# A change to a kernel

A Trainium2 kernel in Tile for eight cores. Each change is traced through the code before it is run; then its result is given, and at the end why.

## The inputs

From the reference program:

~~~python
D_MODEL = 1024
BATCH = 1
SEQ = 512
DEPTH = 2
CHUNK = 64
N_EVEN = (DEPTH + 1) // 2
N_ODD = DEPTH // 2
RMS_EPS = 1e-6
ROPE_THETA = 10000.0
DN_HEADS = 4
DN_DK = 128
DN_DV = 128
DN_CONV = 4
DN_QK = DN_HEADS * DN_DK
DN_V = DN_HEADS * DN_DV
DIFF_HEADS = 4
DIFF_HD = 64
DIFF_QK = DIFF_HEADS * 2 * DIFF_HD
DIFF_V = DIFF_HEADS * 2 * DIFF_HD
Q_BLOCK = 128
IN0_SPLITS = (3 * DN_QK if DN_QK == DN_V else 2 * DN_QK + DN_V, DN_HEADS, DN_HEADS, DN_V, DIFF_QK, DIFF_QK, DIFF_V)
IN0_WIDTH = sum(IN0_SPLITS)
MIX0_OUT = DN_V + DIFF_V
CA_HEADS = 16
CA_HD = D_MODEL // CA_HEADS
CA_LEFT_CHUNKS = 8
REL_CLIP = 256
D_FF = 2816
FFN_CONV = 3
kernel_name = "hybrid_deltanet_diffattn_chunkband_convffn"
_drawn_inputs = setup_float32
def setup_float32(seed: int = 0) -> dict:
    key = jax.random.key(0)
    ks = iter(jax.random.split(key, 40))
    def nrm(shape, scale):
        return jax.random.normal(next(ks), shape, jnp.float32) * scale
    def gain(shape):
        return 1.0 + nrm(shape, 0.02)
    dt = jnp.exp(jax.random.uniform(next(ks), (N_EVEN, DN_HEADS), jnp.float32, math.log(1e-3), math.log(1e-1)))
    return {
        "x": nrm((BATCH, SEQ, D_MODEL), 1.0),
        "even_norm_mix": gain((N_EVEN, D_MODEL)),
        "even_w_in": nrm((N_EVEN, D_MODEL, IN0_WIDTH), D_MODEL ** -0.5),
        "even_dn_conv": nrm((N_EVEN, DN_CONV, 2 * DN_QK + DN_V), DN_CONV ** -0.5),
        "even_dn_A_log": jnp.log(jax.random.uniform(next(ks), (N_EVEN, DN_HEADS), jnp.float32, 1.0, 16.0)),
        "even_dn_dt_bias": dt + jnp.log(-jnp.expm1(-dt)),
        "even_dn_norm": gain((N_EVEN, DN_DV)),
        "even_diff_lambda": nrm((N_EVEN, 4, DIFF_HD), 0.1),
        "even_diff_subln": gain((N_EVEN, 2 * DIFF_HD)),
        "even_w_out": nrm((N_EVEN, MIX0_OUT, D_MODEL), MIX0_OUT ** -0.5),
        "odd_norm_mix": gain((N_ODD, D_MODEL)),
        "odd_w_qkv": nrm((N_ODD, D_MODEL, 3 * CA_HEADS * CA_HD), D_MODEL ** -0.5),
        "odd_rel_bias": nrm((N_ODD, CA_HEADS, 2 * REL_CLIP + 1), 0.2),
        "odd_w_out": nrm((N_ODD, CA_HEADS * CA_HD, D_MODEL), (CA_HEADS * CA_HD) ** -0.5),
        "ffn_norm": gain((DEPTH, D_MODEL)),
        "ffn_w_in": nrm((DEPTH, D_MODEL, 2 * D_FF), D_MODEL ** -0.5),
        "ffn_conv_w": nrm((DEPTH, FFN_CONV, D_FF), FFN_CONV ** -0.5),
        "ffn_conv_b": nrm((DEPTH, D_FF), 0.01),
        "ffn_w_out": nrm((DEPTH, D_FF, D_MODEL), D_FF ** -0.5),
        "final_norm": gain((D_MODEL,)),
    }
def setup_float32(seed=0):
    import zlib
    import numpy as np
    out = dict(_drawn_inputs(seed))
    spreads = {}
    factors = {'even_dn_norm': 6.875,
     'even_diff_subln': 4.756,
     'odd_norm_mix': 8.0,
     'odd_rel_bias': 3.428,
     'ffn_norm': 3.089,
     'ffn_conv_b': 8.0,
     'final_norm': 2.828}
    for name, (base, spread) in spreads.items():
        noise = np.random.default_rng([zlib.crc32(name.encode()), seed]).standard_normal(out[name].shape)
        drawn = base * np.exp(spread * noise) if base else spread * noise
        out[name] = __import__('jax').numpy.asarray(drawn.astype(out[name].dtype))
    for name, factor in factors.items():
        out[name] = (out[name] * factor).astype(out[name].dtype)
    return out
def setup_inputs():
    return {k: jnp.asarray(v).astype(jnp.bfloat16) for k, v in setup_float32(0).items()}
~~~

## The kernel

This version passes the check below. Parts that the changes do not touch are left out, as marked.

~~~python
import contextlib
import math
import numpy as np
import ml_dtypes
import concourse.bass as bass
from concourse import mybir
ALLC = ("core_a", "core_b", "hbm")
# ... lines 8 to 13 stand in the diff
AX = mybir.AxisListType
EPS = 1e-6
NEG = -1.0e30
GROUPS = [list(range(8))]
NP = 2
T = 512 // NP
TT = T // 128
KC = (128, 128, 96)
LAM_INIT = 0.8 - 0.6 * math.exp(-0.3 * 0)
def input_shard_spec():
    return {
        "even_w_out": (None, None, ALLC),
        "odd_w_out": (None, None, ALLC),
        "odd_rel_bias": (None, ALLC, None),
        "odd_norm_mix": (None, ALLC),
        "ffn_norm": (None, ALLC),
        "final_norm": (ALLC,),
        "ffn_conv_w": (None, None, ALLC),
        "ffn_conv_b": (None, ALLC),
        "ffn_w_out": (None, ALLC, None),
    }
CB = {}
def _consts():
    eye = np.eye(128, dtype=np.float32)
    parts = [("ident", eye), ("ones", np.ones((128, 128), np.float32))]
    j = np.arange(128)[:, None]
    i = np.arange(128)[None, :]
    same = (j // 64) == (i // 64)
    parts.append(("flip", eye[::-1].copy()))
    rot = np.zeros((128, 128), np.float32)
    for m in range(128):
        if (m % 64) < 32:
            rot[m + 32, m] = -1.0
        else:
            rot[m - 32, m] = 1.0
    parts.append(("rot", rot))
    parts.append(("strict", (same & (j < i)).astype(np.float32)))
    parts.append(("tri", (same & (j <= i)).astype(np.float32)))
    parts.append(("d4", ((j // 4 == i // 4) & (j < i)).astype(np.float32)))
    for b in (4, 8, 16, 32):
        parts.append((f"lv{b}", ((j // (2 * b) == i // (2 * b)) & (j % (2 * b) < b) & (i % (2 * b) >= b)).astype(np.float32)))
    parts.append(("amask", np.where((j < 64) & (i >= 64), NEG, 0.0).astype(np.float32)))
    o = 0
    for n, a in parts:
        CB[n] = (o, a.shape[1])
        o += a.shape[1]
    return np.concatenate([a for _, a in parts], axis=1).astype(ml_dtypes.bfloat16)
def _rope():
    inv = 1.0 / (10000.0 ** (np.arange(0, 64, 2, dtype=np.float32) / 64.0))
    ang = inv[np.arange(128) % 32][:, None] * np.arange(512, dtype=np.float32)[None, :]
    return np.concatenate([np.cos(ang), np.sin(ang)], axis=1).astype(np.float16)
def kernel(tc, ins, outs):
# ... lines 66 to 69 left out
    with (
        tc.sbuf_pool(name="sb", bufs=1) as sb,
        tc.sbuf_pool(name="wk", bufs=2) as wk,
        tc.psum_pool(name="pp", bufs=8) as pp,
        contextlib.ExitStack() as ctxs,
    ):
        _body(tc, nc, ins, out, cdram, cb_np.shape[1], sb, wk, pp, ctxs)
def _body(tc, nc, ins, out, cdram, CN, sb, wk, pp, ctxs):
    V, S, G, PE = nc.vector, nc.scalar, nc.gpsimd, nc.tensor
# ... lines 79 to 81 left out
    def ps(shape=(128, 512), dt=F32):
        return pp.tile(list(shape), dt, name="ps", tag="ps")
    cb = sb.tile([128, CN], BF, name="cb")
    S.dma_start(out=cb[:, 0:256], in_=cdram[:, 0:256])
    def C(n, a=0, b=None):
        o, w = CB[n]
        return cb[:, o + a : o + (w if b is None else b)]
    cs = z0.tile([128, 1024], HF, name="cs")
    csd = nc.inline_tensor(_rope(), name="kcs")
    x_sb = [z0.tile([128, 1024], BF, name=f"x{t}") for t in range(4)]
# ... lines 92 to 96 left out
    for j in range(3):
        w = z0.tile([128, 8, 128], BF, name=f"w0_{j}")
        nc.sync.dma_start(out=w[:], in_=wv0[:, :, bass.ds(woff + j * 512, 128)])
        W0.append(w)
    h4 = pid % 4
    wg = z0.tile([128, 8, 128], BF, name="w0_g")
    wab = z0.tile([128, 8, 64], BF, name="wab")
# ... lines 104 to 107 left out
    rows = z0.tile([64, 128], BF, name="rows")
    V.memset(rows[:], 0.0)
    S.dma_start(out=rows[0:8, :], in_=ins["even_norm_mix"][0].rearrange("(a p) -> a p", p=128))
    S.dma_start(out=rows[8:10, :], in_=ins["ffn_norm"][:, :])
    S.dma_start(out=rows[10:11, :], in_=ins["odd_norm_mix"][:, :])
    S.dma_start(out=rows[11:12, :], in_=ins["final_norm"][:].unsqueeze(0))
    S.dma_start(out=rows[12:13, :], in_=ins["even_dn_norm"][:, :])
    S.dma_start(out=rows[13:14, :], in_=ins["even_diff_subln"][:, :])
    for j in range(3):
        nc.sync.dma_start(out=rows[14 + 4 * j : 18 + 4 * j, :], in_=ins["even_dn_conv"][0][:, bass.ds(h4 * 128 + 512 * j, 128)])
    R_CW, R_CB = 26, 44
    for m, kc in enumerate(KC):
        S.dma_start(out=rows[R_CW + 6 * m : R_CW + 6 * m + 6, 0:kc], in_=ins["ffn_conv_w"].rearrange("l k c -> (l k) c")[:, m * 128 : m * 128 + kc])
        S.dma_start(out=rows[R_CB + 2 * m : R_CB + 2 * m + 2, 0:kc], in_=ins["ffn_conv_b"][:, m * 128 : m * 128 + kc])
    S.dma_start(out=cb[:, 256:CN], in_=cdram[:, 256:CN])
    S.dma_start(out=cs[:], in_=csd[:, :])
    alog = z0.tile([128, 2], BF, name="alog")
    nc.sync.dma_start(out=alog[:, 0:1], in_=ins["even_dn_A_log"][0:1, bass.ds(h4, 1)].to_broadcast([128, 1]))
    nc.sync.dma_start(out=alog[:, 1:2], in_=ins["even_dn_dt_bias"][0:1, bass.ds(h4, 1)].to_broadcast([128, 1]))
    lamt = z0.tile([128, 256], BF, name="lamt")
    S.dma_start(out=lamt[:], in_=ins["even_diff_lambda"].rearrange("a b c -> a (b c)").to_broadcast([128, 256]))
    xo = z0.tile([128, 4, 128], BF, name="xo")
    nc.sync.dma_start(out=xo[:], in_=ins["x"][0].rearrange("(t p) d -> p t d", p=128)[:, :, bass.ds(pid * 128, 128)])
    wo0 = sb.tile([128, 8, 128], BF, name="wo0")
    nc.sync.dma_start(out=wo0[:], in_=ins["even_w_out"][0].rearrange("(kt p) c -> p kt c", p=128))
    WF, WD = [], []
    def load_ffn(l):
        w = sb.tile([128, 8, 2, 352], BF, name=f"wf{l}")
        src = ins["ffn_w_in"][l].rearrange("(kt p) c -> p kt c", p=128)
        for a in range(2):
            nc.sync.dma_start(out=w[:, :, a, :], in_=src[:, :, bass.ds(pid * 352 + a * 2816, 352)])
        d = sb.tile([128, 3, 1024], BF, name=f"wd{l}")
        nc.sync.dma_start(out=d[:, 0:2, :], in_=ins["ffn_w_out"][l][0:256].rearrange("(m p) c -> p m c", p=128))
        nc.sync.dma_start(out=d[0:96, 2, :], in_=ins["ffn_w_out"][l][256:352])
        WF.append(w)
        WD.append(d)
    load_ffn(0)
    W1 = []
    wv1 = ins["odd_w_qkv"][0].rearrange("(kt p) c -> p kt c", p=128)
    for j in range(3):
        w = sb.tile([128, 8, 128], BF, name=f"w1_{j}")
        nc.sync.dma_start(out=w[:], in_=wv1[:, :, bass.ds(pid * 128 + j * 1024, 128)])
        W1.append(w)
    scr = nc.dram_tensor("rbext", [2, 769], BF)
    nc.sync.dma_start(out=scr[:, 256:769], in_=ins["odd_rel_bias"][0])
    for h in range(2):
        nc.sync.dma_start(out=scr[h, 0:256].unsqueeze(1), in_=ins["odd_rel_bias"][0][h : h + 1, 0:1].to_broadcast([256, 1]))
    U = sb.tile([128, 2, 512], BF, name="U")
    for h in range(2):
        src = bass.AP(scr, h * 769 + 1, [[1, 128], [1, 512]])
        nc.sync.dma_start(out=U[:, h, :], in_=src)
    wo1 = sb.tile([128, 8, 128], BF, name="wo1")
    nc.sync.dma_start(out=wo1[:], in_=ins["odd_w_out"][0].rearrange("(kt p) c -> p kt c", p=128))
    load_ffn(1)
    ident = C("ident")
    idf = sb.tile([128, 128], F32, name="idf")
    V.tensor_copy(idf[:], ident)
    idh = sb.tile([128, 128], HF, name="idh")
    V.tensor_copy(idh[:], ident)
    onesf = sb.tile([128, 128], F32, name="onesf")
    V.memset(onesf[:], 1.0)
    pr = ps((128, 64), BF)
# ... lines 170 to 175 stand in the diff
        a = wk.tile([128, n], F32, name=name + "a", tag="nwa")
        y = wk.tile([128, n], F32, name=name + "y", tag="nwy")
        t = wk.tile([128, n], F32, name=name + "t", tag="nwt")
        V.tensor_scalar(a[:], v, scale, eps, op0=ALU.mult, op1=ALU.add)
        V.tensor_scalar(t[:].bitcast(I32), a[:].bitcast(I32), 1, None, op0=ALU.logical_shift_right)
        V.tensor_scalar(y[:].bitcast(I32), t[:].bitcast(I32), -1, 0x5F3759DF, op0=ALU.mult, op1=ALU.add)
        r = sb.tile([128, n], F32, name=name)
        for it in range(2):
            o = r if it == 1 else y
            V.tensor_tensor(t[:], y[:], y[:], op=ALU.mult)
            V.scalar_tensor_tensor(t[:], t[:], -0.5, a[:], op0=ALU.mult, op1=ALU.mult)
            V.scalar_tensor_tensor(o[:], t[:], 1.5, y[:], op0=ALU.add, op1=ALU.mult)
        return r
    def bcast(colt, n, o, psum=None):
        p_ = ps()
        for t in range(n):
            PE.matmul(p_[:, t * 128 : (t + 1) * 128], lhsT=colt[:, t : t + 1].to_broadcast([128, 128]), rhs=idf[:], start=True, stop=True)
        S.activation(o, p_[:, 0 : n * 128], AF.Copy)
    ssq = z0.tile([128, 4], F32, name="ssq")
    junk = z0.tile([128, 1024], BF, name="junk")
    for t in range(4):
        S.activation(junk[:], x_sb[t][:], AF.Square, accum_out=ssq[:, t : t + 1])
    xT = [z0.tile([128, 512], HF, name=f"xT{k}") for k in range(8)]
    for k in range(8):
        p_ = ps((128, 512), BF)
        for t in range(4):
            PE.transpose(p_[:, t * 128 : (t + 1) * 128], x_sb[t][:, k * 128 : (k + 1) * 128], ident)
        if k % 2 == 0:
            S.activation(xT[k][:], p_[:], AF.Copy, scale=col[:, k : k + 1])
        else:
            V.tensor_scalar(xT[k][:], p_[:], col[:, k : k + 1], None, op0=ALU.mult)
    r0 = newton(ssq[:], 4, 1.0 / 1024, EPS, "r0")
    rb0 = z0.tile([128, 512], F32, name="rb0")
    bcast(r0, 4, rb0[:])
    xres = []
    p_ = ps((128, 512), BF)
    for t in range(4):
        PE.transpose(p_[:, t * 128 : (t + 1) * 128], xo[:, t, :], ident)
    for p in range(NP):
        xr = sb.tile([128, T], F32, name=f"xr0_{p}")
        V.tensor_copy(xr[:], p_[:, p * T : (p + 1) * T])
        xres.append(xr)
    P0 = []
    for j in range(2):
        p_ = ps()
        for k in range(8):
            PE.matmul(p_[:], lhsT=W0[j][:, k, :], rhs=xT[k][:], start=(k == 0), stop=(k == 7))
        pre = z0.tile([128, 516], HF, name=f"pre{j}")
        V.memset(pre[:, 0:4], 0.0)
        V.tensor_tensor(pre[:, 4:516], p_[:], rb0[:], op=ALU.mult)
        P0.append(pre)
    oT = [sb.tile([128, T], HF, name=f"oT{p}") for p in range(NP)]
    def silu2(o, z, n=512):
        th = wk.tile([128, 512], HF, name="th", tag="th")
        S.activation(th[:, 0:n], z, AF.Tanh, scale=0.5)
        V.scalar_tensor_tensor(o, th[:, 0:n], 1.0, z, op0=ALU.add, op1=ALU.mult)
# ... lines 232 to 238 stand in the diff
        pre = z0.tile([128, 516], HF, name="pre2")
        V.memset(pre[:, 0:4], 0.0)
        V.tensor_tensor(pre[:, 4:516], p_[:], rb0[:], op=ALU.mult)
        P0.append(pre)
        pab = ps()
        for k in range(8):
            PE.matmul(pab[0:64, :], lhsT=wab[:, k, :], rhs=xT[k][:], start=(k == 0), stop=(k == 7))
        ab = z0.tile([64, 512], F32, name="ab")
        V.tensor_tensor(ab[:], pab[0:64, :], rb0[0:64, :], op=ALU.mult)
        z = z0.tile([1, 512], F32, name="z")
        e1 = z0.tile([1, 512], F32, name="e1")
        af = z0.tile([128, 2], F32, name="af")
        V.tensor_copy(af[:], alog[:])
        V.tensor_scalar(z[:], ab[0:1, :], af[0:1, 1:2], None, op0=ALU.add)
        S.activation(e1[:], z[:], AF.Abs)
        S.activation(e1[:], e1[:], AF.Exp, scale=-1.0)
        ea = z0.tile([1, 1], F32, name="ea")
        S.activation(ea[:], af[0:1, 0:1], AF.Exp)
        S.activation(e1[:], e1[:], AF.Ln, bias=1.0)
        V.scalar_tensor_tensor(z[:], z[:], 0.0, e1[:], op0=ALU.max, op1=ALU.add)
        V.tensor_scalar(z[:], z[:], ea[:], -1.0, op0=ALU.mult, op1=ALU.mult)
        rs = z0.tile([1, 512], F32, name="rs")
        G.memset(rs[:], 1.0)
        G.memset(rs[:].rearrange("p (c i) -> p c i", i=64)[:, :, 0:1], 0.0)
        gc = z0.tile([1, 512], F32, name="gc")
        V.tensor_tensor_scan(gc[:], rs[:], z[:], 0.0, op0=ALU.mult, op1=ALU.add)
        beta = z0.tile([64, 512], F32, name="beta")
        S.activation(beta[32:33, :], ab[32:33, :], AF.Tanh, scale=0.5)
        V.tensor_scalar(beta[32:33, :], beta[32:33, :], 1.0, 0.5, op0=ALU.add, op1=ALU.mult)
        pg = ps()
        PE.matmul(pg[:], lhsT=onesf[0:1, :], rhs=gc[:], start=True, stop=True)
        GB = z0.tile([128, 512], F32, name="GB")
        V.tensor_copy(GB[:], pg[:])
        pb = ps()
        PE.matmul(pb[:], lhsT=onesf[32:33, :], rhs=beta[32:33, :], start=True, stop=True)
        BB = z0.tile([128, 4, 128], HF, name="BB")
        V.tensor_tensor(BB[:], pb[:].rearrange("p (t i) -> p t i", t=4), C("strict").unsqueeze(1).to_broadcast([128, 4, 128]), op=ALU.mult)
        pc, pc2 = ps(), ps()
        for t in range(4):
            PE.matmul(pc[:, t : t + 1], lhsT=gc[:, t * 128 : (t + 1) * 128], rhs=onesf[0:1, 0:1], start=True, stop=True)
            PE.matmul(pc2[:, t : t + 1], lhsT=beta[32:33, t * 128 : (t + 1) * 128], rhs=onesf[32:33, 0:1], start=True, stop=True)
        gb = z0.tile([128, 8], F32, name="gb")
        V.tensor_copy(gb[:, 0:4], pc[:, 0:4])
        V.tensor_copy(gb[:, 4:8], pc2[:, 0:4])
        glc = z0.tile([128, 4], F32, name="glc")
        GBv = GB[:].rearrange("p (t c i) -> p t c i", t=4, c=2)
# ... lines 285 to 287 left out
        V.tensor_tensor(kdc[:], glc[:], gb[:, 0:4], op=ALU.subtract)
        S.activation(kdc[:], kdc[:], AF.Exp)
        bg = z0.tile([128, 4], F32, name="bg")
        S.activation(bg[:], gb[:, 0:4], AF.Exp)
        V.tensor_tensor(bg[:], bg[:], gb[:, 4:8], op=ALU.mult)
        hbt = sb.tile([128, 4], F32, name="hbt")
        V.tensor_scalar(hbt[:], gb[:, 4:8], 0.5, None, op0=ALU.mult)
        glb = z0.tile([128, 8], F32, name="glb")
        S.activation(glb[:], GB[:].rearrange("p (c i) -> p c i", i=64)[:, :, 63], AF.Exp)
        eg = z0.tile([128, 512], HF, name="eg")
        S.activation(eg[:], GB[:], AF.Exp)
        DT = z0.tile([128, 4, 128], F32, name="DT")
        for t in range(4):
            V.tensor_scalar(DT[:, t, :], GB[:, t * 128 : (t + 1) * 128], gb[:, t : t + 1], 0.0, op0=ALU.subtract, op1=ALU.min)
        S.activation(DT[:], DT[:], AF.Exp)
        y = []
        for j in range(3):
            pcv = ps()
            for a in range(4):
                PE.matmul(pcv[:], lhsT=dg[:, 4 * j + a, :], rhs=P0[j][:, 1 + a : 513 + a], start=(a == 0), stop=(a == 3))
            yj = z0.tile([128, 512], HF, name=f"y{j}")
            silu2(yj[:], pcv[:])
            y.append(yj)
        pn = ps()
        for j in range(2):
            sq = wk.tile([128, 512], BF, name="sq", tag="sq")
            S.activation(sq[:], y[j][:], AF.Square)
            for t in range(4):
                PE.matmul(pn[:, 4 * j + t : 4 * j + t + 1], lhsT=sq[:, t * 128 : (t + 1) * 128], rhs=C("ones", 0, 1), start=True, stop=True)
        rqk = newton(pn[:, 0:8], 8, 1.0, 4.0 * EPS, "rqk")
        V.tensor_scalar(rqk[:, 0:4], rqk[:, 0:4], 128.0**-0.5, None, op0=ALU.mult)
        qk = []
        for j in range(2):
            bct = wk.tile([128, 512], F32, name="bct", tag="bct")
# ... lines 322 to 324 left out
            qk.append(n_)
# ... lines 326 to 329 left out
        pv = ps((128, 512), HF)
        pk = ps((128, 512), HF)
        for t in range(4):
            PE.transpose(pv[:, t * 128 : (t + 1) * 128], y[2][:, t * 128 : (t + 1) * 128], idh[:])
            PE.transpose(pk[:, t * 128 : (t + 1) * 128], kT[:, t * 128 : (t + 1) * 128], idh[:])
        for t in range(4):
            sl = slice(t * 128, (t + 1) * 128)
            V.tensor_scalar(vb[:, t, :], pv[:, sl], hbt[:, t : t + 1], None, op0=ALU.mult)
            V.tensor_scalar(kbg[:, t, :], pk[:, sl], bg[:, t : t + 1], None, op0=ALU.mult)
            S.activation(kd[:, t, :], pk[:, sl], AF.Copy, scale=kdc[:, t : t + 1])
        pkk, pqk = ps(), ps()
        for t in range(4):
            sl = slice(t * 128, (t + 1) * 128)
# ... lines 343 to 345 left out
        bc4 = lambda a: a.unsqueeze(1).to_broadcast([128, 4, 128])
# ... lines 347 to 353 left out
        G.tensor_tensor(qkT[:], tmp2[:], bc4(C("tri")), op=ALU.mult)
        lev = []
        for b in (4, 8, 16, 32):
            m_ = z0.tile([128, 4, 128], HF, name=f"L{b}")
            G.tensor_tensor(m_[:], NT[:], bc4(C(f"lv{b}")), op=ALU.mult)
            lev.append(m_)
        DTr = z0.tile([128, 4, 128], HF, name="DTr")
        V.tensor_tensor(DTr[:], NT[:], bc4(C("d4")), op=ALU.mult)
        pD = ps((128, 512), HF)
        for t in range(4):
            PE.transpose(pD[:, t * 128 : (t + 1) * 128], DTr[:, t, :], idh[:])
        Dn = z0.tile([128, 4, 128], HF, name="Dn")
        S.activation(Dn[:], v4(pD[:]), AF.Copy)
        ImD = z0.tile([128, 4, 128], HF, name="ImD")
        ImDT = z0.tile([128, 4, 128], HF, name="ImDT")
        V.tensor_tensor(ImD[:], bc4(ident), v4(pD[:]), op=ALU.subtract)
        V.tensor_tensor(ImDT[:], bc4(ident), DTr[:], op=ALU.subtract)
# ... lines 371 to 374 left out
        S.activation(D2T[:], v4(pd2[:]), AF.Copy)
        px, pxt = ps(), ps()
        for t in range(4):
            sl = slice(t * 128, (t + 1) * 128)
            PE.matmul(px[:, sl], lhsT=D2T[:, t, :], rhs=ImD[:, t, :], start=True, stop=True)
            PE.matmul(pxt[:, sl], lhsT=ImD[:, t, :], rhs=D2T[:, t, :], start=True, stop=True)
        X = z0.tile([128, 4, 128], HF, name="X0")
        XT = z0.tile([128, 4, 128], HF, name="XT0")
        V.tensor_tensor(X[:], ImD[:], v4(px[:]), op=ALU.add)
        V.tensor_tensor(XT[:], ImDT[:], v4(pxt[:]), op=ALU.add)
        for n, L in enumerate(lev):
            pt = ps()
            for t in range(4):
                PE.matmul(pt[:, t * 128 : (t + 1) * 128], lhsT=L[:, t, :], rhs=X[:, t, :], start=True, stop=True)
            tn = z0.tile([128, 4, 128], HF, name=f"tn{n}")
            S.activation(tn[:], v4(pt[:]), AF.Copy)
# ... lines 391 to 394 left out
            for t in range(4):
                sl = slice(t * 128, (t + 1) * 128)
# ... lines 397 to 399 left out
            if not last:
                Xn = z0.tile([128, 4, 128], HF, name=f"X{n+1}")
                V.tensor_tensor(Xn[:], X[:], v4(px[:]), op=ALU.subtract)
                X = Xn
# ... lines 404 to 407 left out
        for t in range(4):
            sl = slice(t * 128, (t + 1) * 128)
# ... lines 410 to 414 left out
        S.activation(u[:], v4(pu[:]), AF.Copy)
        An = z0.tile([128, 8, 128], HF, name="An")
        for half in range(2):
            pA = ps()
            for c4 in range(4):
                t, o = c4, half * 64
                PE.matmul(pA[:, c4 * 128 : (c4 + 1) * 128], lhsT=w[o : o + 64, t, :], rhs=kd[o : o + 64, t, :], start=True, stop=True)
            S.activation(An[:].rearrange("p (t c) m -> p c t m", c=2)[:, half], v4(pA[:]), AF.Copy, scale=-1.0)
# ... lines 423 to 430 left out
        for t in range(4):
            po = ps((128, 128))
            for cc in range(2):
                c, o = 2 * t + cc, cc * 64
                PE.matmul(po[:, o : o + 64], lhsT=u[:, t, :], rhs=qkT[:, t, o : o + 64], start=True, stop=(Sp is None))
                if Sp is not None:
                    PE.matmul(po[:, o : o + 64], lhsT=Sp[:], rhs=Qp[:, c * 64 : c * 64 + 64], start=False, stop=True)
                if c < 7:
                    pS = ps((128, 128))
                    PE.matmul(pS[:], lhsT=kd[o : o + 64, t, :], rhs=u[o : o + 64, t, :], start=True, stop=(Sp is None))
                    if Sp is not None:
                        PE.matmul(pS[:], lhsT=An[:, c, :], rhs=Sp[:], start=False, stop=True)
                    Sn = z0.tile([128, 128], HF, name=f"S{c}")
                    if Sp is None:
                        V.tensor_copy(Sn[:], pS[:])
                    else:
                        V.scalar_tensor_tensor(Sn[:], Sp[:], glb[:, c : c + 1], pS[:], op0=ALU.mult, op1=ALU.add)
                    Sp = Sn
            ot = ofull[:, t * 128 : (t + 1) * 128]
            S.activation(ot, po[:], AF.Copy)
# ... lines 451 to 458 left out
        G.tensor_scalar(gw[:], col[:, 12:13], 0.5, None, op0=ALU.mult)
        for p in range(NP):
            finish(p, gw, gs)
    ofull = z0.tile([128, 512], F32, name="ofull")
    def finish(p, gcol, gate):
        sq = wk.tile([128, 512], BF, name="sq", tag="sq")
        of = ofull[:, p * T : (p + 1) * T]
        S.activation(sq[:, 0:T], of, AF.Square)
        pn = ps()
        for t in range(TT):
            PE.matmul(pn[:, t : t + 1], lhsT=sq[:, t * 128 : (t + 1) * 128], rhs=C("ones", 0, 1), start=True, stop=True)
        ro = newton(pn[:, 0:TT], TT, 1.0 / 128, EPS, f"ro{p}_{0 if gate is None else 1}")
        bct = wk.tile([128, 512], F32, name="bct", tag="bct")
        bcast(ro, TT, bct[:, 0:T])
        if gate is None:
            V.scalar_tensor_tensor(oT[p][:], of, gcol, bct[:, 0:T], op0=ALU.mult, op1=ALU.mult)
        else:
            t_ = wk.tile([128, 512], F32, name="fin", tag="fin")
            V.scalar_tensor_tensor(t_[:, 0:T], of, gcol[:], bct[:, 0:T], op0=ALU.mult, op1=ALU.mult)
            V.tensor_tensor(oT[p][:], t_[:, 0:T], gate[:, p * T : (p + 1) * T], op=ALU.mult)
    def diff():
        vt = z0.tile([128, 4, 128], HF, name="vt")
        p_ = ps()
# ... lines 482 to 487 left out
        for j in range(2):
            pr_ = ps()
            PE.matmul(pr_[:], lhsT=C("rot"), rhs=P0[j][:, 4:516], start=True, stop=True)
            a_ = wk.tile([128, 512], F32, name="ra", tag="ra")
            b_ = wk.tile([128, 512], F32, name="rb", tag="rb")
            V.scalar_tensor_tensor(a_[:], P0[j][:, 4:516], 0.125 if j == 0 else 1.0, cs[:, 0:512], op0=ALU.mult, op1=ALU.mult)
            V.scalar_tensor_tensor(b_[:], pr_[:], 0.125 if j == 0 else 1.0, cs[:, 512:1024], op0=ALU.mult, op1=ALU.mult)
            r_ = z0.tile([128, 512], HF, name=f"rope{j}")
            V.tensor_tensor(r_[:], a_[:], b_[:], op=ALU.add)
            rp.append(r_)
# ... lines 498 to 500 left out
        ls = z0.tile([128, 2], F32, name="ls")
        V.tensor_reduce(ls[:], lp[:], axis=AX.X, op=ALU.add)
        S.activation(ls[:], ls[:], AF.Exp)
        lam = z0.tile([128, 1], F32, name="lam")
        V.scalar_tensor_tensor(lam[:], ls[:, 0:1], LAM_INIT, ls[:, 1:2], op0=ALU.add, op1=ALU.subtract)
        sw = z0.tile([128, 1], F32, name="sw")
        V.tensor_scalar(sw[:], col[:, 13:14], 1.0 - LAM_INIT, None, op0=ALU.mult)
        for t in range(4):
            L = (t + 1) * 128
            Pm, rc = [], []
            for m in range(2):
                p_ = ps()
                PE.matmul(p_[:, 0:L], lhsT=rp[0][m * 64 : m * 64 + 64, t * 128 : L], rhs=rp[1][m * 64 : m * 64 + 64, 0:L], start=True, stop=False)
                PE.matmul(p_[:, L - 128 : L], lhsT=ident, rhs=C("amask"), start=False, stop=True)
                nm = wk.tile([128, 1], F32, name="nm", tag="nm")
                V.reduce_max(nm[:], p_[:, 0:L], axis=AX.X, negate=True)
                P_ = wk.tile([128, 512], HF, name="P", tag=f"P{m}")
                sm = wk.tile([128, 1], F32, name="sm", tag="sm")
                S.activation(P_[:, 0:L], p_[:, 0:L], AF.Exp, bias=nm[:], accum_out=sm[:])
                r_ = wk.tile([128, 1], F32, name="rc", tag=f"rc{m}")
                V.reciprocal(r_[:], sm[:])
                Pm.append(P_)
                rc.append(r_)
            V.tensor_scalar(rc[1][:], rc[1][:], lam[:], None, op0=ALU.mult)
            V.tensor_scalar(Pm[1][:, 0:L], Pm[1][:, 0:L], rc[1][:], None, op0=ALU.mult)
            A = wk.tile([128, 512], HF, name="A", tag="A")
            V.scalar_tensor_tensor(A[:, 0:L], Pm[0][:, 0:L], rc[0][:], Pm[1][:, 0:L], op0=ALU.mult, op1=ALU.subtract)
            attn_out(A, t, [(vt, 0, 128)], ofull[:, t * 128 : L])
        for p in range(NP):
            finish(p, sw[:], None)
    def attn_out(A, t, vals, dst):
        n = t + 1
        pt = ps((128, 512), HF)
        for b in range(n):
            PE.transpose(pt[:, b * 128 : (b + 1) * 128], A[:, b * 128 : (b + 1) * 128], idh[:])
        AT = wk.tile([128, 512], HF, name="AT", tag="AT")
        S.activation(AT[:, 0 : n * 128], pt[:, 0 : n * 128], AF.Copy)
        (vt_, lo, hi) = vals[0]
        po = ps((128, 128))
        for b in range(n):
            PE.matmul(po[:], lhsT=vt_[:, b, lo:hi], rhs=AT[:, b * 128 : (b + 1) * 128], start=(b == 0), stop=(b == n - 1))
        V.tensor_copy(dst, po[:])
    pidc = nc.partition_id()
    with tc.If(pidc < 4) as cmp:
        deltanet()
    with cmp.Else():
# ... lines 547 to 710 stand in the diff
~~~

## The check

Each version is built for the chip and then run in the instruction-level simulator with its race detector on. The run must end, and the outputs must be finite and agree with the reference within bounds. A version can fail by a data race, a semaphore race, a deadlock, NaN or inf, wrong values, a read of memory that it has not written, or a refusal by the build. The simulator fills memory that was never written with NaN and refuses most reads of bytes that still belong to an earlier tile. Tile gives a tile its slot at its first write; tiles of one tag take their slots in the order in which the code first writes them, while other ready work may be reordered; a deadlock over slots is found when the kernel is built.

## Change 1, to the kernel above

~~~diff
--- before.py
+++ after.py
@@ -8,6 +8,7 @@
 F32 = mybir.dt.float32
 BF = mybir.dt.bfloat16
 HF = mybir.dt.float16
+U16 = mybir.dt.uint16
 I32 = mybir.dt.int32
 AF = mybir.ActivationFunctionType
 ALU = mybir.AluOpType
@@ -170,6 +171,14 @@
     PE.transpose(pr[:], rows[:], ident[0:64, 0:64])
     col = sb.tile([128, 64], F32, name="col")
     V.tensor_copy(col[:], pr[:])
+    DG = []
+    for l in range(2):
+        d = sb.tile([128, 9, 128], BF, name=f"fdg{l}")
+        for m in range(3):
+            for a in range(3):
+                r_ = R_CW + 6 * m + 3 * l + a
+                V.tensor_scalar(d[:, 3 * m + a, :], ident, col[:, r_ : r_ + 1], None, op0=ALU.mult)
+        DG.append(d)
     hb = sb.tile([128, 6], F32, name="hb")
     G.tensor_scalar(hb[:], col[:, R_CB : R_CB + 6], 0.5, None, op0=ALU.mult)
     def newton(v, n, scale, eps, name, pool=None):
@@ -232,7 +241,7 @@
     def deltanet():
         dg = z0.tile([128, 12, 128], BF, name="dg")
         for a in range(12):
-            G.tensor_scalar(dg[:, a, :], ident, col[:, 14 + a : 15 + a], None, op0=ALU.mult)
+            V.tensor_scalar(dg[:, a, :], ident, col[:, 14 + a : 15 + a], None, op0=ALU.mult)
         p_ = ps()
         for k in range(8):
             PE.matmul(p_[:], lhsT=W0[2][:, k, :], rhs=xT[k][:], start=(k == 0), stop=(k == 7))
@@ -547,164 +556,290 @@
         diff()
     z0cm.__exit__(None, None, None)
     z1 = ctxs.enter_context(tc.sbuf_pool(name="z1", bufs=1, reuse_waits="tile"))
-    def gather(src, dst, tag):
-        with tc.collective(replica_groups=GROUPS, shared_outs=[d[:] for d in dst], sems=len(dst)) as cc:
-            inc = [cc.remote_dma_broadcast_einops(d[:], s_[:], remote_sem=cc.sems[i], repeat="R p f -> S p R f") for i, (d, s_) in enumerate(zip(dst, src))]
-            for i, d in enumerate(dst):
-                cc.wait_inc(cc.sems[i], inc[i], acquire=[d[:]])
-    def a2a(src, dst):
-        with tc.collective(replica_groups=GROUPS, shared_outs=[dst[:]], sems=1) as cc:
-            inc = cc.remote_dma_broadcast_einops(dst[:], src[:], remote_sem=cc.sems[0], rearrange="R p S f -> S p R f")
-            cc.wait_inc(cc.sems[0], inc, acquire=[dst[:]])
-    def outproj(src, wts, p, tag, gi):
-        ag = z1.tile([128, 8, T], HF, name=f"ago{tag}_{p}")
-        gather([src], [ag], tag)
+    ET = mybir.EngineType
+    W = T + 2 * TT
+    DST = {}
+    for nm_ in ("oa", "ob"):
+        for p in range(NP):
+            DST[nm_, p] = z1.tile([128, 8, T], HF, name=f"ag{nm_}_{p}")
+    for nm_ in ("xa", "xb", "xc", "xd"):
+        for p in range(NP):
+            DST[nm_, p] = z1.tile([128, 8, W], U16, name=f"ag{nm_}_{p}")
+    for nm_ in ("ra", "rb"):
+        for p in range(NP):
+            DST[nm_, p] = z1.tile([128, 8, T], HF, name=f"rc{nm_}_{p}")
+    keys = list(DST)
+    gu = [[z1.tile([128, 2, 516], HF, name=f"gu{l}_{m}") for m in range(3)] for l in range(2)]
+    for l in range(2):
+        for m in range(3):
+            V.memset(gu[l][m][:, 0, 0:4], 0.0)
+    ctxs.enter_context(tc.manual_schedule(engines={ET.PE, ET.DVE, ET.Activation}))
+    cc = ctxs.enter_context(tc.collective(replica_groups=GROUPS, shared_outs=[DST[k][:] for k in keys], sems=len(keys)))
+    SEM = {k: cc.sems[i] for i, k in enumerate(keys)}
+    def gather(key, src):
+        d = DST[key]
+        inc = cc.remote_dma_broadcast_einops(d[:], src[:], remote_sem=SEM[key], repeat="R p f -> S p R f")
+        cc.wait_inc(SEM[key], inc, acquire=[d[:]])
+    def a2a(key, src):
+        d = DST[key]
+        inc = cc.remote_dma_broadcast_einops(d[:], src[:], remote_sem=SEM[key], rearrange="R p S f -> S p R f")
+        cc.wait_inc(SEM[key], inc, acquire=[d[:]])
+    xres_ = xres
+    def addx(p, lhs, key_in, key_out, gi, half):
+        src = DST[key_in, p]
         p_ = ps()
         for k in range(8):
-            PE.matmul(p_[:, 0:T], lhsT=wts[:, k, :], rhs=ag[:, k, :], start=(k == 0), stop=(k == 7))
-        xn = z1.tile([128, T], F32, name=f"xr{tag}_{p}")
-        V.tensor_tensor(xn[:], p_[:, 0:T], xres[p][:], op=ALU.add)
-        xres[p] = xn
-        return send_x(p, tag, gi)
-    def send_x(p, tag, gi):
-        xn = xres[p]
-        xg = z1.tile([128, T], HF, name=f"xg{tag}_{p}")
-        V.tensor_scalar(xg[:], xn[:], col[:, gi : gi + 1], None, op0=ALU.mult)
+            PE.matmul(p_[:, 0:T], lhsT=lhs(k), rhs=src[:, k, :], start=(k == 0), stop=(k == 7))
+        xn = z1.tile([128, T], F32, name=f"xr{key_out}_{p}")
+        V.scalar_tensor_tensor(xn[:], p_[:, 0:T], half, xres_[p][:], op0=ALU.mult, op1=ALU.add)
+        xres_[p] = xn
         sq = wk.tile([128, 512], BF, name="sq", tag="sq")
         S.activation(sq[:, 0:T], xn[:], AF.Square)
-        pn = ps()
+        xg = z1.tile([128, W], U16, name=f"xg{key_out}_{p}")
+        V.tensor_scalar(xg[:, 0:T].bitcast(HF), xn[:], col[:, gi : gi + 1], None, op0=ALU.mult)
+        yield
         for t in range(TT):
-            PE.matmul(pn[:, t : t + 1], lhsT=sq[:, t * 128 : (t + 1) * 128], rhs=C("ones", 0, 1), start=True, stop=True)
-        st = z1.tile([128, TT], F32, name=f"st{tag}_{p}")
-        V.tensor_copy(st[:], pn[:, 0:TT])
-        xa = z1.tile([128, 8, T], HF, name=f"xa{tag}_{p}")
-        sa = z1.tile([128, 8, TT], F32, name=f"sa{tag}_{p}")
-        gather([xg, st], [xa, sa], tag)
+            PE.matmul(p_[:, T + t : T + t + 1], lhsT=sq[:, t * 128 : (t + 1) * 128], rhs=C("ones", 0, 1), start=True, stop=True)
+        V.tensor_copy(xg[:, T:W].bitcast(F32), p_[:, T : T + TT])
+        gather((key_out, p), xg)
+        yield
+    def rms_r(key, p):
+        xa = DST[key, p]
         ms = wk.tile([128, TT], F32, name="ms", tag="ms")
-        V.tensor_reduce(ms[:], sa[:].rearrange("p r t -> p t r"), axis=AX.X, op=ALU.add)
-        r = newton(ms[:], TT, 1.0 / 1024, EPS, f"r{tag}_{p}", z1)
-        return xa, r
-    def rb_of(r, tag, p):
-        rb = z1.tile([128, T], F32, name=f"rb{tag}_{p}")
+        V.tensor_reduce(ms[:], xa[:].bitcast(F32)[:, :, T // 2 : T // 2 + TT].rearrange("p r t -> p t r"), axis=AX.X, op=ALU.add)
+        return newton(ms[:], TT, 1.0 / 1024, EPS, f"r{key}_{p}")
+    def rb_of(r, key, p):
+        rb = z1.tile([128, T], F32, name=f"rbc{key}_{p}")
         bcast(r, TT, rb[:])
         return rb
-    DG = []
-    for l in range(2):
-        d = z1.tile([128, 9, 128], BF, name=f"fdg{l}")
-        for m in range(3):
+    def ffn(l, p, key, out_key):
+        xa = DST[key, p][:].bitcast(HF)
+        r = rms_r(key, p)
+        pg = [ps() for _ in range(2)]
+        gb_ = lambda m: gu[l][m]
+        c0 = 4 + p * T
+        rb = None
+        act = []
+        def proj(m, a, dst):
+            kc = KC[m]
+            for k in range(8):
+                PE.matmul(dst, lhsT=WF[l][:, k, a, m * 128 : m * 128 + kc], rhs=xa[:, k, 0:T], start=(k == 0), stop=(k == 7))
+        def evac(m, a, src):
+            kc = KC[m]
+            V.tensor_tensor(gu[l][m][0:kc, a, c0 : c0 + T], src, rb[0:kc, :], op=ALU.mult)
+        def conv(m, dst):
+            kc = KC[m]
             for a in range(3):
-                r_ = R_CW + 6 * m + 3 * l + a
-                G.tensor_scalar(d[:, 3 * m + a, :], ident, col[:, r_ : r_ + 1], None, op0=ALU.mult)
-        DG.append(d)
-    G.tensor_scalar(W1[0][:], W1[0][:], 0.125, None, op0=ALU.mult)
-    ctx = [[None] * 3 for _ in range(2)]
-    for l in range(2):
-        for m in range(3):
-            ctx[l][m] = z1.tile([128, 4], HF, name=f"cx{l}_{m}")
-            G.memset(ctx[l][m][:], 0.0)
-    def ffn(l, p, xa, r, tag, gi):
-        rb = rb_of(r, "f" + tag, p)
-        act = []
-        for m, kc in enumerate(KC):
-            p_ = ps()
-            for a in range(2):
-                for k in range(8):
-                    PE.matmul(p_[0:kc, a * T : (a + 1) * T], lhsT=WF[l][:, k, a, m * 128 : m * 128 + kc], rhs=xa[:, k, :], start=(k == 0), stop=(k == 7))
-            gu = wk.tile([128, 2, T + 4], HF, name="gu", tag=f"gu{m}")
-            G.tensor_copy(gu[0:kc, 0, 0:4], ctx[l][m][0:kc, :])
-            V.tensor_tensor(gu[0:kc, :, 4 : T + 4], p_[0:kc, :].rearrange("p (a t) -> p a t", a=2), rb[0:kc, :].unsqueeze(1).to_broadcast([kc, 2, T]), op=ALU.mult)
-            if p + 1 < NP:
-                G.tensor_copy(ctx[l][m][0:kc, :], gu[0:kc, 0, T : T + 4])
-            pc = ps()
-            for a in range(3):
-                PE.matmul(pc[0:kc, 0:T], lhsT=DG[l][0:kc, 3 * m + a, 0:kc], rhs=gu[0:kc, 0, 2 + a : 2 + a + T], start=(a == 0), stop=(a == 2))
+                PE.matmul(dst, lhsT=DG[l][0:kc, 3 * m + a, 0:kc], rhs=gu[l][m][0:kc, 0, c0 - 2 + a : c0 - 2 + a + T], start=(a == 0), stop=(a == 2))
+        def fin(m, src):
+            kc = KC[m]
             th = wk.tile([128, 512], HF, name="th", tag="th")
-            S.activation(th[0:kc, 0:T], pc[0:kc, 0:T], AF.Tanh, scale=0.5, bias=hb[0:kc, 2 * m + l : 2 * m + l + 1])
+            S.activation(th[0:kc, 0:T], src, AF.Tanh, scale=0.5, bias=hb[0:kc, 2 * m + l : 2 * m + l + 1])
             s1 = wk.tile([128, T], HF, name="s1", tag="s1")
-            V.scalar_tensor_tensor(s1[0:kc, :], pc[0:kc, 0:T], col[0:kc, R_CB + 2 * m + l : R_CB + 2 * m + l + 1], gu[0:kc, 1, 4 : T + 4], op0=ALU.add, op1=ALU.mult)
+            V.scalar_tensor_tensor(s1[0:kc, :], src, col[0:kc, R_CB + 2 * m + l : R_CB + 2 * m + l + 1], gu[l][m][0:kc, 1, c0 : c0 + T], op0=ALU.add, op1=ALU.mult)
             a_ = wk.tile([128, T], HF, name="act", tag=f"act{m}")
             V.scalar_tensor_tensor(a_[0:kc, :], th[0:kc, 0:T], 1.0, s1[0:kc, :], op0=ALU.add, op1=ALU.mult)
             act.append(a_)
-        sg = z1.tile([128, 8, T], HF, name=f"sg{tag}_{p}")
-        for d2 in range(4):
-            p_ = ps()
-            for e in range(2):
-                d = 2 * d2 + e
-                for m, kc in enumerate(KC):
-                    PE.matmul(p_[:, e * T : (e + 1) * T], lhsT=WD[l][0:kc, m, d * 128 : (d + 1) * 128], rhs=act[m][0:kc, :], start=(m == 0), stop=(m == 2))
+        H = lambda t, i, kc: t[0:kc, i * T : (i + 1) * T]
+        ga, gb = ps(), ps()
+        proj(0, 0, H(ga, 0, KC[0]))
+        yield
+        proj(1, 0, H(ga, 1, KC[1]))
+        rb = rb_of(r, key, p)
+        evac(0, 0, H(ga, 0, KC[0]))
+        evac(1, 0, H(ga, 1, KC[1]))
+        yield
+        proj(2, 0, H(gb, 0, KC[2]))
+        evac(2, 0, H(gb, 0, KC[2]))
+        yield
+        ua = ps()
+        proj(0, 1, H(gb, 1, KC[0]))
+        evac(0, 1, H(gb, 1, KC[0]))
+        yield
+        ca = ps()
+        conv(0, H(ca, 0, KC[0]))
+        fin(0, H(ca, 0, KC[0]))
+        proj(1, 1, H(ua, 0, KC[1]))
+        evac(1, 1, H(ua, 0, KC[1]))
+        yield
+        conv(1, H(ca, 1, KC[1]))
+        fin(1, H(ca, 1, KC[1]))
+        proj(2, 1, H(ua, 1, KC[2]))
+        evac(2, 1, H(ua, 1, KC[2]))
+        yield
+        cb_ = ps()
+        conv(2, H(cb_, 0, KC[2]))
+        fin(2, H(cb_, 0, KC[2]))
+        sg = z1.tile([128, 8, T], HF, name=f"sg{l}_{p}", tag=f"sg{p}")
+        po = [ps() for _ in range(4)]
+        def outp(d, ms_):
+            for m in ms_:
+                kc = KC[m]
+                PE.matmul(po[d // 2][:, (d % 2) * T : (d % 2 + 1) * T], lhsT=WD[l][0:kc, m, d * 128 : (d + 1) * 128], rhs=act[m][0:kc, :], start=(m == 0), stop=(m == 2))
+        def oev(d2):
             o_ = sg[:, 2 * d2 : 2 * d2 + 2, :]
-            i_ = p_[:].rearrange("p (a t) -> p a t", a=2)
+            i_ = po[d2][:].rearrange("p (a t) -> p a t", a=2)
             if d2 % 2 == 0:
                 S.activation(o_, i_, AF.Copy)
             else:
                 V.tensor_copy(o_, i_)
-        rc = z1.tile([128, 8, T], HF, name=f"rc{tag}_{p}")
-        a2a(sg, rc)
-        p_ = ps()
-        for k in range(8):
-            PE.matmul(p_[:, 0:T], lhsT=ident, rhs=rc[:, k, :], start=(k == 0), stop=(k == 7))
-        xn = z1.tile([128, T], F32, name=f"xr{tag}_{p}")
-        V.scalar_tensor_tensor(xn[:], p_[:, 0:T], 0.5, xres[p][:], op0=ALU.mult, op1=ALU.add)
-        xres[p] = xn
-        return send_x(p, "n" + tag, gi)
-    g0 = [outproj(oT[p], wo0, p, "a", 8) for p in range(NP)]
-    g1 = [ffn(0, p, *g0[p], "b", 10) for p in range(NP)]
+        for d in (0, 2, 4, 6):
+            outp(d, (0, 1))
+        yield
+        for d2 in range(4):
+            outp(2 * d2, (2,))
+            outp(2 * d2 + 1, (0, 1, 2))
+            oev(d2)
+            if d2 == 1:
+                yield
+        a2a((out_key, p), sg)
+        yield
     qk1 = z1.tile([128, 2, 512], HF, name="qk1")
     v1 = z1.tile([128, 4, 128], HF, name="v1")
-    o1 = [z1.tile([128, T], HF, name=f"o1_{p}") for p in range(NP)]
-    g2 = []
-    for p in range(NP):
-        xa, r = g1[p]
-        rb = rb_of(r, "q", p)
+    def qkv(p):
+        xa = DST["xb", p][:].bitcast(HF)
+        r = rms_r("xb", p)
         p_ = ps()
         for j in range(2):
             for k in range(8):
-                PE.matmul(p_[:, j * T : (j + 1) * T], lhsT=W1[j][:, k, :], rhs=xa[:, k, :], start=(k == 0), stop=(k == 7))
-        V.tensor_tensor(qk1[:, :, p * T : (p + 1) * T], p_[:].rearrange("p (a t) -> p a t", a=2), rb[:].unsqueeze(1).to_broadcast([128, 2, T]), op=ALU.mult)
+                PE.matmul(p_[:, j * T : (j + 1) * T], lhsT=W1[j][:, k, :], rhs=xa[:, k, 0:T], start=(k == 0), stop=(k == 7))
+            if j == 0:
+                yield
+        rb = rb_of(r, "xb", p)
+        for j in range(2):
+            V.scalar_tensor_tensor(qk1[:, j, p * T : (p + 1) * T], p_[:, j * T : (j + 1) * T], 0.125 if j == 0 else 1.0, rb[:], op0=ALU.mult, op1=ALU.mult)
+        yield
         pv = ps()
         for t in range(TT):
             for k in range(8):
                 PE.matmul(pv[:, t * 128 : (t + 1) * 128], lhsT=xa[:, k, t * 128 : (t + 1) * 128], rhs=W1[2][:, k, :], start=(k == 0), stop=(k == 7))
-            V.tensor_scalar(v1[:, p * TT + t, :], pv[:, t * 128 : (t + 1) * 128], r[:, t : t + 1], None, op0=ALU.mult)
-        for tl in range(TT):
-            t = p * TT + tl
-            n = t + 1
-            L = n * 128
-            po = ps((128, 128))
-            for h in range(2):
-                hs = slice(h * 64, h * 64 + 64)
-                p_ = ps()
-                PE.matmul(p_[:, 0:L], lhsT=qk1[hs, 0, t * 128 : L], rhs=qk1[hs, 1, 0:L], start=True, stop=False)
-                PE.matmul(p_[:, 0:L], lhsT=C("flip"), rhs=U[:, h, 512 - L : 512], start=False, stop=False)
-                PE.matmul(p_[:, L - 128 : L], lhsT=ident, rhs=C("amask"), start=False, stop=True)
-                nm = wk.tile([128, 1], F32, name="nm", tag="nm")
-                V.reduce_max(nm[:], p_[:, 0:L], axis=AX.X, negate=True)
-                P_ = wk.tile([128, 512], HF, name="P", tag=f"P{h}")
-                sm = wk.tile([128, 1], F32, name="sm", tag="sm")
-                S.activation(P_[:, 0:L], p_[:, 0:L], AF.Exp, bias=nm[:], accum_out=sm[:])
-                r_ = wk.tile([128, 1], F32, name="rc", tag=f"rc{h}")
-                V.reciprocal(r_[:], sm[:])
-                V.tensor_scalar(P_[:, 0:L], P_[:, 0:L], r_[:], None, op0=ALU.mult)
-                pt = ps((128, 512), HF)
-                for b in range(n):
-                    PE.transpose(pt[:, b * 128 : (b + 1) * 128], P_[:, b * 128 : (b + 1) * 128], idh[:])
-                AT = wk.tile([128, 512], HF, name="AT", tag="AT")
-                S.activation(AT[:, 0:L], pt[:, 0:L], AF.Copy)
-                for b in range(n):
-                    PE.matmul(po[hs, :], lhsT=v1[:, b, hs], rhs=AT[:, b * 128 : (b + 1) * 128], start=(b == 0), stop=(b == n - 1))
-            V.tensor_copy(o1[p][:, tl * 128 : (tl + 1) * 128], po[:])
-        g2.append(outproj(o1[p], wo1, p, "c", 9))
-    g3 = [ffn(1, p, *g2[p], "d", 11) for p in range(NP)]
-    for p in range(NP):
-        xa, r = g3[p]
+        for t in range(TT):
+            S.activation(v1[:, p * TT + t, :], pv[:, t * 128 : (t + 1) * 128], AF.Copy, scale=r[:, t : t + 1])
+        yield
+    def attn(p):
+        units = [(p * TT + tl, h) for tl in range(TT) for h in range(2)]
+        n_u = len(units)
+        o1 = z1.tile([128, T], HF, name=f"o1_{p}")
+        PS, PM, SM, PT, AT_, PO = {}, {}, {}, {}, {}, {}
+        def score(i):
+            t, h = units[i]
+            L = (t + 1) * 128
+            hs = slice(h * 64, h * 64 + 64)
+            p_ = ps()
+            PE.matmul(p_[:, 0:L], lhsT=C("flip"), rhs=U[:, h, 512 - L : 512], start=True, stop=False)
+            PE.matmul(p_[:, L - 128 : L], lhsT=ident, rhs=C("amask"), start=False, stop=False)
+            PE.matmul(p_[:, 0:L], lhsT=qk1[hs, 0, t * 128 : L], rhs=qk1[hs, 1, 0:L], start=False, stop=True)
+            nm = wk.tile([128, 1], F32, name="nm", tag="nm")
+            V.reduce_max(nm[:], p_[:, 0:L], axis=AX.X, negate=True)
+            P_ = wk.tile([128, 512], HF, name="P", tag=f"P{h}")
+            sm = wk.tile([128, 1], F32, name="sm", tag=f"sm{h}")
+            S.activation(P_[:, 0:L], p_[:, 0:L], AF.Exp, bias=nm[:], accum_out=sm[:])
+            PM[i], SM[i] = P_, sm
+        def scale(i):
+            t, h = units[i]
+            L = (t + 1) * 128
+            r_ = wk.tile([128, 1], F32, name="rc", tag=f"rc{h}")
+            V.reciprocal(r_[:], SM[i][:])
+            V.tensor_scalar(PM[i][:, 0:L], PM[i][:, 0:L], r_[:], None, op0=ALU.mult)
+        def trans(i):
+            t, h = units[i]
+            pt = ps((128, 512), HF)
+            for b in range(t + 1):
+                PE.transpose(pt[:, b * 128 : (b + 1) * 128], PM[i][:, b * 128 : (b + 1) * 128], idh[:])
+            A_ = wk.tile([128, 512], HF, name="AT", tag=f"AT{h}")
+            L = (t + 1) * 128
+            S.activation(A_[:, 0:L], pt[:, 0:L], AF.Copy)
+            AT_[i] = A_
+        def pv(i):
+            t, h = units[i]
+            hs = slice(h * 64, h * 64 + 64)
+            if h == 0:
+                PO[t] = ps((128, 128))
+            for b in range(t + 1):
+                PE.matmul(PO[t][hs, :], lhsT=v1[:, b, hs], rhs=AT_[i][:, b * 128 : (b + 1) * 128], start=(b == 0), stop=(b == t))
+            if h == 1:
+                tl = t - p * TT
+                V.tensor_copy(o1[:, tl * 128 : (tl + 1) * 128], PO[t][:])
+        for i in range(n_u + 3):
+            if i < n_u:
+                score(i)
+            if 0 <= i - 1 < n_u:
+                scale(i - 1)
+            if 0 <= i - 2 < n_u:
+                trans(i - 2)
+            if 0 <= i - 3 < n_u:
+                pv(i - 3)
+            if i == n_u + 2:
+                gather(("ob", p), o1)
+            yield
+    def final(p):
+        xa = DST["xd", p][:].bitcast(HF)
+        r = rms_r("xd", p)
         for t in range(TT):
             p_ = ps((128, 1024), HF)
             for k in range(8):
                 PE.transpose(p_[:, k * 128 : (k + 1) * 128], xa[:, k, t * 128 : (t + 1) * 128], idh[:])
             ob = wk.tile([128, 1024], BF, name="ob", tag="ob")
-            if t % 2 == 0:
-                V.tensor_scalar(ob[:], p_[:], r[:, t : t + 1], None, op0=ALU.mult)
-            else:
-                S.activation(ob[:], p_[:], AF.Copy, scale=r[:, t : t + 1])
+            V.tensor_scalar(ob[:, 0:512], p_[:, 0:512], r[:, t : t + 1], None, op0=ALU.mult)
+            S.activation(ob[:, 512:1024], p_[:, 512:1024], AF.Copy, scale=r[:, t : t + 1])
             tok = p * T + t * 128
             nc.sync.dma_start(out=out[0, tok : tok + 128, :], in_=ob[:])
+            yield
+    def run(g, n=99):
+        for _ in range(n):
+            if next(g, g) is g:
+                return
+    def weave(a, b, na=1, nb=1):
+        done = [False, False]
+        while not all(done):
+            for i, (g, n) in enumerate(((a, na), (b, nb))):
+                for _ in range(n):
+                    if next(g, g) is g:
+                        done[i] = True
+    wo = lambda w: lambda k: w[:, k, :]
+    eye = lambda k: idh[:]
+    for p in range(NP):
+        gather(("oa", p), oT[p])
+    run(addx(0, wo(wo0), "oa", "xa", 8, 1.0))
+    run(addx(1, wo(wo0), "oa", "xa", 8, 1.0))
+    run(ffn(0, 0, "xa", "ra"))
+    fB = ffn(0, 1, "xa", "ra")
+    rA = addx(0, eye, "ra", "xb", 10, 0.5)
+    run(fB, 5)
+    run(rA, 1)
+    run(fB, 1)
+    run(rA)
+    run(fB)
+    run(qkv(0))
+    rB = addx(1, eye, "ra", "xb", 10, 0.5)
+    aA = attn(0)
+    run(aA, 3)
+    run(rB, 1)
+    run(aA, 1)
+    run(rB)
+    run(aA)
+    run(qkv(1))
+    aB = attn(1)
+    oA = addx(0, wo(wo1), "ob", "xc", 9, 1.0)
+    run(aB, 2)
+    run(oA, 1)
+    run(aB, 1)
+    run(oA)
+    run(aB)
+    fA = ffn(1, 0, "xc", "rb")
+    oB = addx(1, wo(wo1), "ob", "xc", 9, 1.0)
+    run(fA, 4)
+    run(oB, 1)
+    run(fA, 1)
+    run(oB)
+    run(fA)
+    fB = ffn(1, 1, "xc", "rb")
+    rA = addx(0, eye, "rb", "xd", 11, 0.5)
+    run(fB, 5)
+    run(rA, 1)
+    run(fB, 1)
+    run(rA)
+    run(fB)
+    run(final(0))
+    run(addx(1, eye, "rb", "xd", 11, 0.5))
+    run(final(1))
~~~

### Trace

1. Hunks in order.
   - A dtype name `U16` is added.
   - `DG` (tiles `fdg0`, `fdg1`) moves from `z1` to `sb` and from GpSimd to VectorE.
   - The `dg` build in `deltanet` moves from GpSimd to VectorE.
   - The tail is rewritten. All receive tiles are declared up front in `DST`. One collective with 16 semaphores replaces many. A manual schedule covers PE, DVE and Activation. `gu` becomes a persistent `z1` tile. RMS statistics travel inside the activation message. Generators are interleaved by `run`.

2. Is `DG` fed before use? `V.tensor_copy(col[:], pr[:])` comes directly before it, and `ident` is set above that. `r_` peaks at 26+12+3+2 = 43, which lies below `R_CB` = 44 and inside `col`'s 64 columns. The operands are a bf16 SBUF tensor and an fp32 `[128,1]` pointer scalar, which the Trainium skill (VectorE: DVE Perf Modes) allows.

3. Message layout: `W` = 256+4 = 260 uint16, a row of 520 bytes. `xg[:, 0:T].bitcast(HF)` fills 512 bytes. `xg[:, T:W].bitcast(F32)` fills two fp32 at byte 512, which is 4-aligned. On receipt, `xa[:].bitcast(F32)` is [128,8,130], and `T // 2 : T // 2 + TT` is 128:130, the same bytes. The reduction over `r` of "p t r" sums eight cores. Matmul consumers take columns 0:T or a slice inside them. No statistic is read as data.

4. Are the semaphores reused? `keys` holds oa, ob (4), xa to xd (8), ra, rb (4): 16, equal to `sems=len(keys)`. Each key is sent once: oa by the first loop, xa, xb, xc, xd by the eight `addx`, ob by the two `attn`, ra and rb by the four `ffn`. No wait can be met by another message's increment. Every destination has its own `z1` tile listed in `shared_outs`, so no later message overwrites an unread one.

5. Does any reader precede its `wait_inc` in program order?
   - `rA` on ra/0 runs after `run(ffn(0, 0, ...))`, whose last act is the a2a.
   - `qkv(0)` follows `run(rA)`, which gathers xb/0.
   - `rB` on ra/1 follows `run(fB)`.
   - `qkv(1)` follows `run(rB)`.
   - `oA` follows `run(aA)`; `oB` follows `run(aB)`.
   - `fA` follows `run(oA)`; the second `fB` follows `run(oB)`.
   - `final(0)` follows `run(rA)`, and `final(1)` follows the last `addx`.
   
   All cores execute one order, and each send stands before its own wait, so no printed line makes a cycle between cores.

6. Could program order on three engines deadlock over PSUM slots? In `ffn` the first writes run ga, the `bcast` tile, gb, ca, ua, cb_, po[0..3]. `pg` is never written, so it takes no slot. At po, ga, gb, the broadcast, ca and ua have had their last readers emitted (`evac`, `fin`), leaving cb_ plus four po. The interleaved `addx` holds one bank, and finishes before po. At most about six banks are open, and each reuse waits on an instruction already issued. In `attn`, at most a few score tiles, one `pt` and two `PO` are open. This closes below eight.

7. Work tags with two buffers: units are (t0,h0),(t0,h1),(t1,h0),(t1,h1), so `P0`, `P1`, `sm0`, `sm1`, `AT0`, `AT1` each get exactly two tiles per `attn`. `nm` is released by its Exp. `act{m}` has one tile per ffn, and the two ffns do not overlap. `sg{p}`, one slot, is rewritten in layer 1 after the layer-0 send, which is long complete because its result was consumed. Nothing waits forward.

8. Accumulation bits. The page on PSUM says a starting matmul clears the whole bank over the quadrants written.
   - In `po`, the half-0 groups stay open across the yield: `outp(d, (0, 1))` for d = 0,2,4,6, one group per bank. `outp(2 * d2, (2,))` closes each before `outp(2 * d2 + 1, ...)` starts half 1.
   - In `addx`, the statistics start at columns 256 and 257 after the 0:256 group is complete and evacuated.
   - `gb` half 0 (96 rows) is closed before half 1 starts.
   - `PO` uses rows 0:64 then 64:128, which are disjoint quadrants.
   - In `score` the flip matmul over 0:L now has `start=True`, covering the mask and query-key columns that add to it.
   
   Each case holds.

9. Same-bank access by two engines: `final` reads halves of one bank on VectorE and ScalarE, and `conv(1)` writes `ca` beside `fin(0)`'s reads. These are accesses to one tile, and dependencies at bank level are generated by Tile; the manual schedule fixes order and no printed line turns off waits.

10. Convolution history. p=0 has c0 = 4, and a=0 reads 2:258; columns 0:4 come from `V.memset(gu[l][m][:, 0, 0:4], 0.0)`. p=1 has c0 = 260 and reads from 258, written by p=0's `evac` into 4:260. The last tap ends at 516, the tile's width. For m=2 only rows 0:96 are written and read. `rb` is rebound in `ffn` before the first `evac`.

11. Numbers. The removed 0.125 on `W1[0]` reappears in `0.125 if j == 0 else 1.0`. The factor 0.5 stays in `addx`. `eye` is fp16 identity against fp16 data. `v1` is scaled by `r[:, t]` over tokens on partitions. In `final`, both halves use the same `r`. The values match.

12. Space, in bytes per partition.
    - `z1`: 16384 (oa, ob) + 33280 + 16384 + 12480 (gu) + 8192 (xr) + 4352 (xg) + 6144 + 8192 (sg) + 4096 = 109504.
    - Printed `sb`: about 59900. Printed `wk`: about 20800 twice, 41600.
    - The total is near 211000 against about 212,800 (about 208 KiB).
    
    The old printed total was near 209000. Left-out lines may hold more `wk` tiles, and `z0` with `sb` up by 4608 is only partly visible. So it fits on the printed lines by about 2 KB, but cannot be closed fully.

13. Weighing: no race, cycle, unwritten read or wrong index follows from the printed code. The riskiest new access is the fp32 view of the packed receive tile, closed by `xg[:, T:W].bitcast(F32)` matching 128:130. The remaining doubt is the space margin, which would be a build refusal. The forecast is that the version passes.

Verdict before the run: it passes the check (chance of passing: 69 in 100).

### Result

The version passed the check.

## Why change 1 passed

A near version produced NaN or inf:

~~~text
concourse.bass_interp.WorkerFailure: Worker process crashed during simulation: 1 (exit code 1), 2 (exit code 1), 3 (exit code 1), 4 (exit code 1), 5 (exit code 1), 6 (exit code 1), 7 (exit code 1), 8 (exit code 1)
Worker 1 raised bass_rust.NonfiniteError: xgxa_0_1140 has 6 nan elements, 0.018028846153846156%
(The other workers' errors are in this exception's `raised`, and on stderr.)
~~~

From that version to this one (the hunks that bear on the fault; one other is left out):

~~~diff
--- before.py
+++ after.py
@@ -9,4 +9,5 @@
 BF = mybir.dt.bfloat16
 HF = mybir.dt.float16
+U16 = mybir.dt.uint16
 I32 = mybir.dt.int32
 AF = mybir.ActivationFunctionType
@@ -564,5 +565,5 @@
     for nm_ in ("xa", "xb", "xc", "xd"):
         for p in range(NP):
-            DST[nm_, p] = z1.tile([128, 8, W], HF, name=f"ag{nm_}_{p}")
+            DST[nm_, p] = z1.tile([128, 8, W], U16, name=f"ag{nm_}_{p}")
     for nm_ in ("ra", "rb"):
         for p in range(NP):
@@ -595,6 +596,6 @@
         sq = wk.tile([128, 512], BF, name="sq", tag="sq")
         S.activation(sq[:, 0:T], xn[:], AF.Square)
-        xg = z1.tile([128, W], HF, name=f"xg{key_out}_{p}")
-        V.tensor_scalar(xg[:, 0:T], xn[:], col[:, gi : gi + 1], None, op0=ALU.mult)
+        xg = z1.tile([128, W], U16, name=f"xg{key_out}_{p}")
+        V.tensor_scalar(xg[:, 0:T].bitcast(HF), xn[:], col[:, gi : gi + 1], None, op0=ALU.mult)
         yield
         for t in range(TT):
@@ -613,5 +614,5 @@
         return rb
     def ffn(l, p, key, out_key):
-        xa = DST[key, p]
+        xa = DST[key, p][:].bitcast(HF)
         r = rms_r(key, p)
         pg = [ps() for _ in range(2)]
@@ -703,5 +698,5 @@
     v1 = z1.tile([128, 4, 128], HF, name="v1")
     def qkv(p):
-        xa = DST["xb", p]
+        xa = DST["xb", p][:].bitcast(HF)
         r = rms_r("xb", p)
         p_ = ps()
@@ -779,5 +774,5 @@
             yield
     def final(p):
-        xa = DST["xd", p]
+        xa = DST["xd", p][:].bitcast(HF)
         r = rms_r("xd", p)
         for t in range(TT):
~~~

The packed message could most easily have broken at its tail: `xg[:, T:W].bitcast(F32)` stores two fp32 sums where a row otherwise holds fp16 values.

The near version declared `xg` and the receive tiles as `HF`. Its message counts 6 NaN in `xgxa_0`, 0.018028846…%, which is 6 of 128 × 260 = 33280 elements. The send reads `src[:]` without a bitcast, so the check judged the tile through an fp16 view.

The tail gives 128 × 4 = 512 halfwords, 256 of them low halves of fp32 sums. A low half is mantissa bits; about one in 32 has all five fp16 exponent bits set, so about 8 would be expected. The message names no instruction. The version that passed writes the same values to columns 0:T and its outputs are finite, so the 6 lie in the tail. A high half would need a sum of at least 2^121 to set those five bits, so they are low halves.

Here `xg = z1.tile([128, W], U16, ...)` is sent through `src[:]` with no bitcast, so the send reads only integers, which cannot be NaN. Each use names its real type: `xg[:, 0:T].bitcast(HF)`, `DST[key, p][:].bitcast(HF)` in `ffn`, and likewise in `qkv` and `final`.

The deciding rule is that finiteness is judged in the dtype of the view through which an operand is read; the message agrees with it. The old kernel kept the sums in separate F32 tiles `st` and `sa`. The bytes sent are the same either way, so harm on a chip from the near version is unlikely, not run.

The trace in hindsight. Step 3 decided it: 260 uint16, 520 bytes, sums at byte 512, fp32 columns 128:130, all correct on recount. It and step 13 name the right access but check offsets, not why `U16` rather than `HF` is needed.

Step 10 is false in "For m=2 only rows 0:96 are written and read": `V.memset(gu[l][m][:, 0, 0:4], 0.0)` writes all 128 rows of columns 0:4; `evac` and `conv` keep to 96. No effect.

Step 6 is false in "leaving `cb_` plus four `po`": `fin(2, H(cb_, 0, KC[2]))` stands before the first `outp`, so the last readers of `cb_` have been emitted by then too. Fewer banks are held than it counted, so its conclusion stands.

Step 12 recounts with 32-byte padding: 109504 + 59904 + 41600 = 211008, about 1,800 under about 212,800. It rested partly on left-out lines; the pass shows the build found room. Step 9 guessed that the manual schedule leaves waits in place; no race was reported in this run.

To carry over. When a change packs fp32 bits into a tile beside 16-bit floats, check the dtype of each view that reads the packed part: under this check, a read through an fp16 view can show NaN in the packed halves, while a read through a uint16 view does not.
